# A change to a kernel

A Trainium2 kernel in raw Bass. Each change is traced through the code before it is run; then its result is given, and at the end why.

## The inputs

From the reference program:

~~~python
D_MODEL = 1024
BATCH = 1
SEQ = 512
DEPTH = 2
CHUNK = 64
N_MIXERS = 2
N_SSD_LAYERS = (DEPTH + 1) // 2
N_SWA_LAYERS = DEPTH // 2
EPS = 1e-6
D_FF = 4 * D_MODEL
SSD_HEAD_DIM = 64
SSD_INNER = (3 * D_MODEL) // 2
SSD_HEADS = SSD_INNER // SSD_HEAD_DIM
SSD_GROUPS = 4
SSD_STATE = 128
SSD_CONV = 4
SSD_GN = SSD_GROUPS * SSD_STATE
SSD_CONV_DIM = SSD_INNER + 2 * SSD_GN
SSD_IN = SSD_INNER + SSD_CONV_DIM + SSD_HEADS
SWA_HEAD_DIM = 64
SWA_Q_HEADS = D_MODEL // SWA_HEAD_DIM
SWA_KV_HEADS = 4
SWA_WINDOW = 128
SWA_WINDOW_CHUNKS = SWA_WINDOW // CHUNK
SWA_Q_WIDTH = SWA_Q_HEADS * SWA_HEAD_DIM
SWA_KV_WIDTH = SWA_KV_HEADS * SWA_HEAD_DIM
SWA_IN = SWA_Q_WIDTH + 2 * SWA_KV_WIDTH
MEM_TOKENS = 256
MEM_HEADS = 4
MEM_HEAD_DIM = 128
MEM_WIDTH = MEM_HEADS * MEM_HEAD_DIM
REL_BUCKETS = 32
REL_MAX_DIST = 128
kernel_name = "hybrid_ssd_swa_sink_memxattn_trunk"
~~~

The reference program's inputs, by name, type and shape:

~~~text
x: float32 [1, 512, 1024]
mem: float32 [1, 256, 1024]
ssd_w_in: float32 [1, 1024, 4632]
ssd_conv_w: float32 [1, 4, 2560]
ssd_conv_b: float32 [1, 2560]
ssd_dt_bias: float32 [1, 24]
ssd_A_log: float32 [1, 24]
ssd_D: float32 [1, 24]
ssd_gate_norm: float32 [1, 1536]
ssd_w_out: float32 [1, 2048, 1024]
swa_w_in: float32 [1, 1024, 2048]
swa_sinks: float32 [1, 16]
swa_w_out: float32 [1, 1536, 1024]
rel_bias: float32 [32, 16]
mem_norm: float32 [2, 1024]
w_mem_kv: float32 [2, 1024, 1024]
norm_mix_pre: float32 [2, 1024]
norm_mix_post: float32 [2, 1024]
norm_mlp_pre: float32 [2, 1024]
norm_mlp_post: float32 [2, 1024]
w_up: float32 [2, 1024, 4096]
w_down: float32 [2, 4096, 1024]
~~~

## The kernel

This version passes the check below. Parts that the changes do not touch are left out, as marked.

~~~python
import math
from contextlib import ExitStack
import numpy as np
import concourse.bass as bass
from concourse import mybir
F32 = mybir.dt.float32
F32R = mybir.dt.float32r
ALU = mybir.AluOpType
ACT = mybir.ActivationFunctionType
AX = mybir.AxisListType
P = 128
T, D, FF, M = 512, 1024, 4096, 256
KT, NT, MT = D // P, T // P, M // P
EPS = 1e-6
HD, SH, SG, SR = 64, 24, 4, 6
SI = SH * HD
XBC = SI + 2 * SG * P
TAPS = 4
C_DT, C_QM0 = SI + XBC, SI + XBC + SH
QH, KVH, CH = 16, 4, 64
NCH = T // CH
MH = 4
# ... lines 23 to 31 stand in the diff
B_QA, N_QA = 34, 28
B_Q1, N_Q1 = 35, 29
B_QB, N_QB = 36, 30
B_W1, N_W1 = 37, 31
# ... lines 36 to 42 stand in the diff
def bucket_onehot():
    rel = np.arange(-127, 65)
    n = np.abs(rel)
# ... lines 46 to 49 left out
def build(nc, a, out):
    ctx = ExitStack()
    with ctx:
        def sem(name):
            return ctx.enter_context(nc.semaphore(name))
        base = (nc.sbuf_base + 31) // 32 * 32
        ctx.enter_context(nc.sbuf_tensor("arena", [P, ARENA // 4], F32))
        pool = base + POOL
        at = [base]
        def put(name, shape, dt=F32, off=None):
            size = int(np.prod(shape[1:])) * 4
            where = at[0] if off is None else pool + int(off * 1024)
            assert where + size <= base + ARENA, name
            if off is None:
                at[0] += (size + 31) // 32 * 32
            return nc.alloc_sbuf_tensor_at(name, shape, dt, offset=where)
# ... lines 66 to 70 left out
        memKT = [put(f"memKT{i}", [P, MH, M]) for i in range(2)]
        memV = [put(f"memV{i}", [P, MT, MH * P]) for i in range(2)]
        ident = put("ident", [P, P])
        upper = put("upper", [P, P])
        after = put("after", [P, P])
# ... lines 76 to 79 left out
        small = put("small", [P, 14, NT * SH])
        msum = put("msum", [P, 4, 16])
        gsum = put("gsum", [P, 2, 16])
        sink_row = put("sink_row", [P, QH])
        sinkb = put("sinkb", [P, 2, 8])
        eps = put("eps", [P, 8])
# ... lines 86 to 93 stand in the diff
        mhi = [put("mhi0", [P, KT, M], F32R, 32), put("mhi1", [P, KT, M], F32R, 64)]
        mlo = [put("mlo0", [P, KT, M], F32R, 40), put("mlo1", [P, KT, M], F32R, 72)]
        sq0 = [put(f"sq0{i}", [P, T], F32, 48 + 2 * i) for i in range(2)]
        ub0 = [put(f"ub0{i}", [P, T], F32, 52 + 2 * i) for i in range(2)]
        rstd_m = put("rstd_m", [P, M], F32, 56)
        par_rows = put("par_rows", [P, 2, P], F32, 60)
        rb = put("rb", [NBUCKET, QH], F32, 61)
        onehot = put("onehot", [NBUCKET, REL], F32, 61.25)
        rel_t = put("rel_t", [QH, REL], F32, 62.25)
        sz = put("sz", [P, NT, 3, 512], F32, 0)
# ... lines 104 to 119 stand in the diff
        ysq = put("ysq", [P, SR * HD], F32, 104.5)
        state = put("state", [P, SH, HD], F32, 106)
        Btok = put("Btok", [P, SG, P], F32, 112)
        CBm = put("CBm", [P, SG, P], F32, 114)
# ... lines 124 to 133 stand in the diff
        ub = [put(f"ub{i}", [P, T], F32, 20 + 2 * i) for i in range(2)]
        rstd = put("rstd", [P, T], F32, 88)
        sqsum = put("sqsum", [P, T], F32, 90)
        hidhi = put("hidhi", [P, 4, 4, T], F32R, 24)
        hidlo = put("hidlo", [P, 4, 4, T], F32R, 56)
        kT = put("kT", [CH, KVH, T], F32, 0)
        V = put("V", [P, NT, KVH * CH], F32, 8)
        V2 = put("V2", [P, NT, KVH * CH], F32, 12)
        qmT1 = put("qmT1", [P, MH, T], F32, 16)
# ... lines 143 to 145 left out
        mp1 = [put(f"mp1{i}", [P, 2, M], F32, 108 + 2 * i) for i in range(2)]
        ymhi1 = put("ymhi1", [P, MH, T], F32R, 92)
# ... lines 148 to 151 left out
        bias = nc.alloc_sbuf_tensor_at("bias", [P, 8, P], F32, offset=kv_at)
# ... lines 153 to 161 left out
        G = [ctx.enter_context(nc.psum_tensor(f"G{i}", [P, 512], F32)) for i in range(4)]
        X = [ctx.enter_context(nc.psum_tensor(f"X{i}", [P, 512], F32)) for i in range(4)]
# ... lines 164 to 168 left out
        bank_free = [sem(f"bank_free{i}") for i in range(4)]
        mem_in, x_in, par_in, dtw_in, bc_in = (
# ... lines 171 to 178 left out
        h_ready = sem("h_ready")
        sq_ready, sq_used = sem("sq_ready"), sem("sq_used")
        hsq_ready, hsq_added = sem("hsq_ready"), sem("hsq_added")
        cmean_ready, croot_ready, diag_ready, rrow_ready = (
            sem(n) for n in ("cmean_ready", "croot_ready", "diag_ready", "rrow_ready"))
        rstd_ready = sem("rstd_ready")
        root_ready = sem("root_ready")
        u_ready, uhi_ready, ulo_ready = sem("u_ready"), sem("uhi_ready"), sem("ulo_ready")
# ... lines 187 to 193 stand in the diff
            sem(n) for n in ("s_tr", "s_xread", "s_bread", "s_cb", "s_cbm"))
        s_in, s_seg, s_exp, s_m = sem("s_in"), sem("s_seg"), sem("s_exp"), sem("s_m")
        s_xdec, s_st, s_state, s_decayed = (
            sem(n) for n in ("s_xdec", "s_st", "s_state", "s_decayed"))
        s_off, s_y, s_yread, s_gated, s_gsq = (
            sem(n) for n in ("s_off", "s_y", "s_yread", "s_gated", "s_gsq"))
        gate_root, gate_done = sem("gate_root"), sem("gate_done")
        y_tr, y_hi, y_lo = sem("y_tr"), sem("y_hi"), sem("y_lo")
        ma_s, ma_neg, ma_exp, ma_p, ma_tr, ma_pT, ma_o, ma_hi, ma_lo = (
            sem(n) for n in ("ma_s", "ma_neg", "ma_exp", "ma_p", "ma_tr", "ma_pT", "ma_o", "ma_hi", "ma_lo"))
# ... lines 204 to 210 left out
        def group_ready(eng, n, p_end, b):
            if b < 3:
                eng.wait_ge(out_ready, 3 * n + b + 1)
            else:
                eng.wait_ge(panel_done, p_end)
        block = ctx.enter_context(nc.Block())
        @block.sync
        def _(sp):
            def load(src, blk, q):
                if not (isinstance(blk, int) and 4 * blk + q < 2):
                    sp.wait_ge(lo_done, 4 * blk + q - 1)
                sp.dma_start(raw[q % 2][:, :, :], src).then_inc(raw_in[q % 2], 16)
            def view(w, c0, groups):
                return w[:, c0:c0 + 512 * groups].rearrange("(q k p) (j n) -> q j p k n", k=2, p=P, n=512)
            sp.dma_start(mem_tok[:, :, :], a["mem"][0].rearrange("(t p) d -> p t d", p=P)).then_inc(mem_in, 16)
            v = [view(a["w_mem_kv"][i], 0, 2) for i in range(2)]
            for q in range(2):
                load(v[0][q, 0], B_MEM, q)
            sp.dma_start(x_tok[:, :, :], a["x"][0].rearrange("(t p) d -> p t d", p=P)).then_inc(x_in, 16)
            for n in range(4):
# ... lines 231 to 236 stand in the diff
                    load(v[q, j], B_Z + j, q)
            v = view(a["ssd_w_in"][0], SI, G_X)
# ... lines 239 to 247 stand in the diff
                    load(v[q, j], B_W0 + 2 * j + q // 4, q % 4)
            def mlp(i, blk):
                up = view(a["w_up"][i], 0, 8)
                down = a["w_down"][i].rearrange("(f q k p) (j n) -> f q j p k n", f=2, q=8, k=2, n=512)
                for f in range(2):
                    with sp.Fori(0, 4) as j:
# ... lines 254 to 338 left out
        def _(act):
# ... lines 340 to 362 left out
            def ahead(blk, qs=range(4)):
                for q in qs:
                    hi(blk + (q + LOOK) // 4, (q + LOOK) % 4)
# ... lines 366 to 423 left out
            ahead(B_MEM + 2)
            u_hi(U0[1], uhi, ub0)
            mem_copy(1, 0)
            ahead(B_MEM + 3)
# ... lines 428 to 438 stand in the diff
                def x_copy(b):
                    group_ready(act, N_X + j, 4 * (B_X + j) + 4, b)
                    act.activation(xpad[b % 2][:, TAPS - 1:], G[b][:, :], ACT.Copy).then_inc(bank_free[b], 1)
                def x_tanh_of(b):
                    act.wait_ge(conv_ready, 4 * j + b + 1)
                    act.activation(tanh[b % 2][:, :], conv[b % 2][:, :], ACT.Tanh).then_inc(x_tanh, 1)
                x_copy(0)
                for b in range(1, 4):
# ... lines 447 to 463 stand in the diff
            def gate_square(u):
                c, g = divmod(u, SG)
                act.wait_ge(s_gated, u + 1)
                act.activation(ysq[:, :], sz_t[:, c, 384 * g:384 * g + 384], ACT.Square,
                               accum_out=gsum[:, 0, u:u + 1]).then_inc(s_gsq, 1)
            for c in range(NT):
# ... lines 470 to 474 left out
                for g in range(SG):
                    u = SG * c + g
                    for r in range(2):
# ... lines 478 to 480 left out
                        act.activation(Eseg[r][:, :, :], X[r][:, 0:384].rearrange("p (a n) -> p a n", a=3),
                                       ACT.Exp).then_inc(s_exp, 1)
# ... lines 483 to 486 left out
            for u in (14, 15):
                act.wait_ge(s_gsq, u)
                gate_square(u)
# ... lines 490 to 522 stand in the diff
                act.dma_start(bias[CH * s:CH * s + CH, :, :], rowsv[s][:, :, 0:P]).then_inc(bias_in, 16)
            for f in range(12):
                act.wait_ge(y_tr, f + 1)
                act.activation(y0hi[:, f, :], X[f % 2][:, :], ACT.Copy, scale=g_gate[:, f:f + 1]).then_inc(y_hi, 1)
# ... lines 527 to 594 left out
            def w_exp(u):
# ... lines 596 to 598 left out
                for r in range(4):
                    act.activation(sc[u % 2][:, r, 0:w], sc[u % 2][:, r, 0:w], ACT.Exp,
                                   bias=satt[:, 1, 4 * u + r:4 * u + r + 1],
                                   accum_out=satt[:, 3, 4 * u + r:4 * u + r + 1]).then_inc(a_exp, 1)
# ... lines 603 to 616 left out
            ahead(B_QA)
            ahead(B_Q1, (0,))
            w_exp(0)
            for u in range(7):
                ahead(B_Q1 + (u + 1) // 4, ((u + 1) % 4,))
# ... lines 622 to 631 stand in the diff
            pre_norm(4, g_mlp_pre[1])
            mlp(1, N_F1, B_F1)
            root_column(6)
            for k in range(0, KT, 2):
                act.wait_ge(o_tr, k + 1)
                act.activation(o_tok[:, :, P * k:P * k + P], G[k % 4][:, :].rearrange("p (t n) -> p t n", t=NT),
                               ACT.Copy).then_inc(o_copied[0], 1)
        @block.vector
        def _(dve):
            steps = [0]
            def link(ins):
                steps[0] += 1
                ins.then_inc(dve_step, 1)
                dve.wait_ge(dve_step, steps[0])
# ... lines 646 to 651 left out
            def ahead(blk, qs=range(4)):
                for q in qs:
                    lo(blk + (q + LOOK) // 4, (q + LOOK) % 4)
# ... lines 655 to 718 left out
            for k in range(KT):
                dve.wait_ge(tr_ready, 4 + k + 1)
                dve.tensor_copy(hT[:, k, :], X[1 + k % 3][:, :]).then_inc(h_ready, 1)
            ahead(B_MEM + 1)
            u_tiles(8, memT, g_mem[1], rstd_m[:, :], ub0, mhi[1], mlo[1])
            ahead(B_MEM + 2)
            dve.wait_ge(root_ready, 2)
            link(dve.reciprocal(rstd[:, :], rstd[:, :]))
            u_tiles(U0[1], hT, g_mix_pre[0], rstd[:, :], ub0, uhi, ulo)
            ahead(B_MEM + 3)
# ... lines 729 to 736 stand in the diff
                                             in1=G[b][:, :], op0=ALU.add, op1=ALU.mult).then_inc(bank_free[b], 1)
            for i in range(2):
                link(dve.memset(xpad[i][:, 0:TAPS - 1], 0.0))
            dve.wait_ge(rel_out, 16)
            with dve.Fori(0, G_X) as j:
                ahead(B_X + j)
                def convolve(b):
                    dve.wait_ge(bank_free[b], N_X + j + 1)
# ... lines 745 to 747 left out
                    for n, w in enumerate((2, 1, 0)):
                        dve.wait_ge(conv_step, 12 * j + 3 * b + n + 1)
                        dve.scalar_tensor_tensor(out=c, in0=x[:, w:w + T], scalar=conv_w[:, w, j, b:b + 1], in1=c,
                                                 op0=ALU.mult, op1=ALU.add).then_inc(conv_ready if w == 0 else conv_step, 1)
                def silu(b):
                    dve.wait_ge(x_tanh, 4 * j + b + 1)
                    dve.scalar_tensor_tensor(out=xbcT[:, j, b, :], in0=tanh[b % 2][:, :], scalar=1.0,
                                             in1=conv[b % 2][:, :], op0=ALU.add, op1=ALU.mult).then_inc(xbc_done, 1)
                    dve.wait_ge(xbc_done, 4 * j + b + 1)
                convolve(0)
                for b in range(1, 4):
# ... lines 759 to 798 stand in the diff
                for r in range(2):
                    dve.wait_ge(s_exp, 2 * u + r + 1)
                    if u >= 1:
                        dve.wait_ge(s_y, u)
                    dve.tensor_tensor(Mseg[r][:, :, :], Eseg[r][:, :, :],
                                      CBm[:, g:g + 1, :].to_broadcast([P, 3, P]), ALU.mult).then_inc(s_m, 1)
# ... lines 805 to 829 left out
            for c in range(NT):
# ... lines 831 to 834 left out
                for j in range(3):
# ... lines 836 to 840 left out
                    dve.tensor_tensor(yacc[:, hs, :], xv, bcast[:, 2, hs].unsqueeze(2).to_broadcast([P, 8, HD]),
                                      ALU.mult).then_inc(s_xread, 1)
                dve.wait_ge(s_xread, 6 * (c + 1))
                dve.wait_ge(s_cb, c + 1)
                dve.tensor_tensor(CBm[:, :, :], G[3][:, :].rearrange("p (g l) -> p g l", g=SG),
                                  upper[:, :].unsqueeze(1).to_broadcast([P, SG, P]), ALU.mult).then_inc(s_cbm, 1)
                dve.wait_ge(s_cbm, c + 1)
                masked(SG * c)
                for g in range(1, SG):
# ... lines 850 to 880 stand in the diff
                c, g = divmod(u, SG)
                zv = sz_t[:, c, 384 * g:384 * g + 384]
                dve.tensor_scalar(zv, zv, gsum[:, 1, u:u + 1], None, ALU.mult).then_inc(gate_done, 1)
            for f in range(12):
                dve.wait_ge(y_hi, f + 1)
                dve.scalar_tensor_tensor(out=y0lo[:, f, :], in0=X[f % 2][:, :], scalar=g_gate[:, f:f + 1],
# ... lines 887 to 1008 left out
            for u in range(7):
                ahead(B_Q1 + (u + 1) // 4, ((u + 1) % 4,))
                w_step(u)
                if u == 2:
                    for b in range(4):
                        group_ready(dve, N_Q1, 4 * B_Q1 + 4, b)
                        dve.scalar_tensor_tensor(out=qmT1[:, b, :], in0=G[b][:, :], scalar=float(P) ** -0.5,
                                                 in1=rstd[:, :], op0=ALU.mult, op1=ALU.mult).then_inc(bank_free[b], 1)
# ... lines 1017 to 1022 stand in the diff
            memory_lo(1, ymhi1, ymlo1, G, MH - 1)
            out_proj(B_W1, 6, 2)
# ... lines 1025 to 1027 left out
            for k in range(1, KT, 2):
# ... lines 1029 to 1032 left out
        def _(pe):
            def gemm(n, blk, panels, form, x_wait, q0=0, after_bank=None):
                for q in range(panels):
                    s = (q0 + q) % 4
                    pe.wait_ge(lo_done, 4 * blk + q0 + q + 1)
                    x_wait(2 * q)
                    x_wait(2 * q + 1)
                    for b in range(4):
                        if q == 0 and not (isinstance(n, int) and n == 0):
                            pe.wait_ge(bank_free[b], n)
                        for k in range(2):
                            kt = 2 * q + k
                            todo = form(b, s, k, kt)
                            for x, (o, st, mv, fresh) in enumerate(todo):
                                mm = pe.matmul(o, st, mv, start=(kt == 0 and fresh),
                                               stop=(q == panels - 1 and k == 1), skip_group_check=True)
                        if b == 3:
                            mm.then_inc(panel_done, 1)
                        elif q == panels - 1:
                            mm.then_inc(out_ready, 1)
                        if after_bank is not None:
                            after_bank(q, b)
            def weights_still(x_of):
                def form(b, s, k, kt):
                    xh, xl = x_of(kt)
                    cols = slice(P * b, P * b + P)
                    o = G[b][:, 0:xh.shape[1]]
                    return [(o, whi[s][:, k, cols], xh, True), (o, whi[s][:, k, cols], xl, False),
                            (o, wlo[s][:, k, cols], xh, False)]
                return form
            def x_still(hi_t, lo_t):
                def form(b, s, k, kt):
                    rows = slice(P * b, P * b + P)
                    return [(G[b][:, :], hi_t[:, kt, rows], whi[s][:, k, :], True),
                            (G[b][:, :], lo_t[:, kt, rows], whi[s][:, k, :], False),
                            (G[b][:, :], hi_t[:, kt, rows], wlo[s][:, k, :], False)]
                return form
# ... lines 1070 to 1090 left out
            def u_wait(c0):
                return lambda kt: pe.wait_ge(ulo_ready, c0 + kt + 1)
# ... lines 1093 to 1099 left out
            def mean_column(n):
                for t in range(NT):
                    mm = pe.matmul(X[0][:, t:t + 1], sqsum[:, P * t:P * t + P], mean[:, 0:1], start=True, stop=True)
# ... lines 1103 to 1112 left out
            def pre_mean(m):
                def after_bank(q, b):
                    if (q, b) == (2, 1):
                        pe.wait_ge(hsq_added, 7 * (m - 1))
                        mean_column(2 * m - 3)
                    if (q, b) == (3, 0):
                        pe.wait_ge(h_ready, 8 * m + 8)
                        root_row(2 * m - 3)
# ... lines 1121 to 1129 left out
            for j in range(4):
                for x in range(4):
                    k, t = 2 * j + x // 2, x % 2
                    tr = pe.transpose(G[j][:, P * x:P * x + P], mem_tok[:, t, P * k:P * k + P], ident[:, :])
# ... lines 1134 to 1137 left out
            for k in range(KT):
                if k == 2:
                    pe.wait_ge(rel_sb, 1)
                if k >= 3:
                    pe.wait_ge(h_ready, 8 + k - 2)
                for t in range(NT):
                    tr = pe.transpose(X[1 + k % 3][:, P * t:P * t + P], x_tok[:, t, P * k:P * k + P], ident[:, :])
                tr.then_inc(tr_ready, 1)
            mean_square(1, sq0, T)
# ... lines 1147 to 1169 stand in the diff
            def segments(u):
                for r in range(2):
                    pe.wait_ge(s_in, 2 * u + r + 1)
# ... lines 1173 to 1176 left out
            def unit(u):
# ... lines 1178 to 1192 left out
                for r in range(2):
                    pe.wait_ge(s_m, 2 * u + r + 1)
                    for x in range(3):
                        h = 3 * r + x
                        mm = pe.matmul(Ybank[g % 2][:, HD * h:HD * h + HD], Mseg[r][:, x, :], Xdt[:, SR * g + h, :],
                                       start=True, stop=True)
                mm.then_inc(s_y, 1)
            pe.wait_ge(xbc_done, 20)
            pe.wait_ge(cs_exp, 1)
            for c in range(NT):
# ... lines 1203 to 1209 stand in the diff
                        pe.wait_ge(s_cbm, c)
                    for x in range(4):
                        ct = 4 * j + x
                        tr = pe.transpose(G[j][:, P * x:P * x + P], xbc_t[:, ct, chunk], ident[:, :])
                    tr.then_inc(s_tr, 1)
                segments(SG * c)
                pe.wait_ge(s_bread, c + 1)
                for g in range(SG):
                    mm = pe.matmul(G[3][:, P * g:P * g + P], xbc_t[:, 12 + g, chunk], xbc_t[:, 16 + g, chunk],
                                   start=True, stop=True)
                mm.then_inc(s_cb, 1)
                pe.wait_ge(s_xread, 6 * (c + 1))
                for g in range(SG):
# ... lines 1223 to 1266 stand in the diff
                    pe.wait_ge(ma_exp, 16)
                if f >= 2:
                    pe.wait_ge(y_lo, f - 1)
                for t in range(NT):
                    tr = pe.transpose(X[f % 2][:, P * t:P * t + P], sz_t[:, t, P * f:P * f + P], ident[:, :])
                tr.then_inc(y_tr, 1)
# ... lines 1273 to 1303 left out
            def w_scores(u):
# ... lines 1305 to 1308 left out
                for r in range(4):
                    kv = (4 * hf + r) // 2
                    st = qT[:, 4 * hf + r, c, :, :].rearrange("p s q -> p (s q)")
# ... lines 1312 to 1315 left out
                    for to, n, keys in parts:
                        mm = pe.matmul(X[u % 2][:, P * r + to:P * r + to + n], st, kT[:, kv, keys],
                                       start=True, stop=True)
                mm.then_inc(a_s, 1)
            def w_values(u):
# ... lines 1321 to 1326 left out
                for g in range(2):
                    kv = 2 * hf + g
                    for s in range(2):
                        mm = pe.matmul(X[3][CH * s:CH * s + CH, P * g:P * g + P],
# ... lines 1331 to 1333 left out
            def w_transposes(u):
# ... lines 1335 to 1338 left out
                for r in range(4):
                    tr = pe.transpose(X[2][0:w, P * r:P * r + P], sc[u % 2][:, r, 0:w], ident[:, :])
                tr.then_inc(a_tr, 1)
            def behind(u0):
                def after_bank(q, b):
                    u = u0 + q
                    if u < 0:
                        if b == 3:
                            for x in range(4):
                                pe.wait_ge(bank_free[x], N_QA + 1)
                            w_scores(0)
                    elif b == 0:
                        w_scores(u + 1)
                    elif b == 1:
                        w_transposes(u)
                    elif b == 2 and u >= 1:
                        if u == 1:
                            pe.wait_ge(v2_done, 2)
                        w_values(u - 1)
                return after_bank
            gemm(N_Q1, B_Q1, 4, weights_still(u_of), u_wait(U0[3]), after_bank=behind(-1))
            gemm(N_QB, B_QB, 4, weights_still(u_of), u_wait(U0[3]), after_bank=behind(3))
            for u in range(7, 2 * NCH):
                if u == 7:
                    for b in range(4):
                        pe.wait_ge(bank_free[b], N_QB + 1)
                if u + 1 < 2 * NCH:
# ... lines 1366 to 1371 stand in the diff
            memory_values(1, mpT1, G, MH - 1)
            pe.wait_ge(ma_lo, 2 * MH)
            def y1_of(kt):
# ... lines 1375 to 1387 left out
            for k in range(KT):
# ... lines 1389 to 1391 left out
                for t in range(NT):
                    tr = pe.transpose(G[k % 4][:, P * t:P * t + P], hT[:, k, P * t:P * t + P], ident[:, :])
# ... lines 1394 to 1410 left out
~~~

## The check

Each version is built for the chip and then run in the instruction-level simulator with its race detector on. The run must end, and the outputs must be finite and agree with the reference within bounds. A version can fail by a data race, a semaphore race, a deadlock, NaN or inf, wrong values, a read of memory that it has not written, or a refusal by the build. The simulator fills memory that was never written with NaN and refuses most reads of bytes that still belong to an earlier tile. The race detector takes semaphore waits and drains, with what follows from them, as order. Queue order serves between TensorE's matmuls and transposes, except in the row-tile case below; on another engine it does not order a compute instruction's write after an earlier compute instruction's read, whatever the distance. It also counts as data races, when nothing orders them, two engines on one PSUM bank and 32-partition quadrant, reads included; two matmuls from different row tiles of one tiling mode into one bank and quadrant; and two Pool instructions in which different Q7 cores both read or both write the same 16 partitions, the cores being counted from each operand's start partition. A wait on an engine's compute instruction covers its earlier compute instructions. Most reads of SBUF or PSUM bytes last written under another tensor's name are refused, padding included.

## Change 1, to the kernel above

~~~diff
--- before.py
+++ after.py
@@ -23,9 +23,9 @@
 NBUCKET, REL = 32, 192
 LOOK = 3
 B_MEM, N_MEM = 0, 0
-B_Z, N_Z, G_Z = 4, 4, 3
-B_X, N_X, G_X = 7, 7, 5
-B_Q0, N_Q0 = 12, 12
+B_Q0, N_Q0 = 4, 4
+B_Z, N_Z, G_Z = 5, 5, 3
+B_X, N_X, G_X = 8, 8, 5
 B_W0, N_W0 = 13, 13
 B_F0, N_F0 = 17, 15
 B_KV, N_KV = 33, 27
@@ -36,7 +36,7 @@
 B_F1, N_F1 = 40, 33
 N_PANELS = 4 * (B_F1 + 16)
 ARENA = 211968
-POOL = 83968
+POOL = 83456
 R_RAW, R_ABS, R_E, R_1E, R_LN, R_E1, R_T, R_Q, R_DT, R_DA, R_CS, R_AFT, R_TOT, R_A = range(14)
 U0 = [0, 16, 24, 32, 40]
 S0 = [0, 8, 16, 24, 32]
@@ -86,8 +86,8 @@
         rcol = put("rcol", [P, 2, NT])
         bcast = put("bcast", [P, 3, SH])
         assert at[0] <= pool, at[0] - pool
-        uhi = put("uhi", [P, KT, T], F32R, 92)
-        ulo = put("ulo", [P, KT, T], F32R, 108)
+        uhi = put("uhi", [P, KT, T], F32R, 92.125)
+        ulo = put("ulo", [P, KT, T], F32R, 108.125)
         x_tok = put("x_tok", [P, NT, D], F32, 0)
         mem_tok = put("mem_tok", [P, MT, D], F32, 16)
         memT = put("memT", [P, KT, M], F32, 24)
@@ -104,16 +104,19 @@
         sz_t = sz[:, :, :, :].rearrange("p t a n -> p t (a n)")
         xbcT = put("xbcT", [P, G_X, 4, T], F32, 24)
         xbc_t = xbcT[:, :, :, :].rearrange("p j b t -> p (j b) t")
-        qmT0 = put("qmT0", [P, MH, T], F32, 64)
-        xpad = [put(f"xpad{i}", [P, TAPS - 1 + T], F32, 72 + 2.25 * i) for i in range(2)]
-        conv = [put(f"conv{i}", [P, T], F32, 76.5 + 2 * i) for i in range(2)]
-        tanh = [put(f"tanh{i}", [P, T], F32, 80.5 + 2 * i) for i in range(2)]
+        qmT0 = put("qmT0", [P, MH, T], F32, 24)
+        mp0 = [put(f"mp0{i}", [P, 2, M], F32, 32 + 2 * i) for i in range(2)]
+        mpT0 = [put(f"mpT0{i}", [P, MT, T], F32, 36 + 4 * i) for i in range(2)]
+        ymhi0 = put("ymhi0", [P, MH, T], F32R, 64)
+        ymlo0 = put("ymlo0", [P, MH, T], F32R, 72)
+        xpad = [put(f"xpad{i}", [P, TAPS - 1 + T], F32, 84 + 2.03125 * i) for i in range(2)]
+        conv = [put(f"conv{i}", [P, T], F32, 88.0625 + 2 * i) for i in range(2)]
+        tanh = [put(f"tanh{i}", [P, T], F32, 80 + 2 * i) for i in range(2)]
         dtw = put("dtw", [P, KT, SH], F32, 85)
         dthi = put("dthi", [P, KT, SH], F32R, 86)
         dtlo = put("dtlo", [P, KT, SH], F32R, 87)
-        ymhi0 = put("ymhi0", [P, MH, T], F32R, 72)
-        ymlo0 = put("ymlo0", [P, MH, T], F32R, 80)
-        Xdt = put("Xdt", [P, SH, HD], F32, 88)
+        dtT = put("dtT", [SH, T], F32, 88)
+        Xdt = put("Xdt", [P, SH, HD], F32, 80)
         yacc = put("yacc", [P, SH, HD], F32, 94)
         Xdec = [put(f"Xdec{i}", [P, SR, HD], F32, 100 + 1.5 * i) for i in range(2)]
         yoff = put("yoff", [P, SR, HD], F32, 103)
@@ -124,10 +127,8 @@
         Eseg = [put(f"Eseg{i}", [P, 3, P], F32, 116 + 1.5 * i) for i in range(2)]
         Mseg = [put(f"Mseg{i}", [P, 3, P], F32, 119 + 1.5 * i) for i in range(2)]
         seg_in = [put(f"seg_in{i}", [P, 3, P], F32, 122 + 1.5 * i) for i in range(2)]
-        mp0 = [put(f"mp0{i}", [P, 2, M], F32, 88 + 2 * i) for i in range(2)]
-        mpT0 = [put(f"mpT0{i}", [P, MT, T], F32, 94 + 4 * i) for i in range(2)]
         y0hi = put("y0hi", [P, 12, T], F32R, 24)
-        y0lo = put("y0lo", [P, 12, T], F32R, 48)
+        y0lo = put("y0lo", [P, 12, T], F32R, 94)
         outT = put("outT", [P, 2, 4, T], F32, 0)
         out_t = outT[:, :, :, :].rearrange("p j b t -> p (j b) t")
         sq = [put(f"sq{i}", [P, T], F32, 16 + 2 * i) for i in range(2)]
@@ -187,7 +188,8 @@
         psq_ready, psq_added = sem("psq_ready"), sem("psq_added")
         z_tanh, conv_step, conv_ready, x_tanh, xbc_done = (
             sem(n) for n in ("z_tanh", "conv_step", "conv_ready", "x_tanh", "xbc_done"))
-        dthi_done, dtlo_done, dt_mm = sem("dthi_done"), sem("dtlo_done"), sem("dt_mm")
+        dthi_done, dtlo_done, dt_mm, dt_copied, dt_tr = (
+            sem(n) for n in ("dthi_done", "dtlo_done", "dt_mm", "dt_copied", "dt_tr"))
         dt_act, dt_dve = sem("dt_act"), sem("dt_dve")
         cs_mm, cs_exp = sem("cs_mm"), sem("cs_exp")
         s_tr, s_xread, s_bread, s_cb, s_cbm = (
@@ -231,6 +233,9 @@
                 for q in range(4):
                     if 4 * n + q >= 2:
                         load(v[n // 2][q, n % 2], B_MEM + n, q)
+            v = view(a["ssd_w_in"][0], C_QM0, 1)
+            for q in range(4):
+                load(v[q, 0], B_Q0, q)
             v = view(a["ssd_w_in"][0], 0, G_Z)
             with sp.Fori(0, G_Z) as j:
                 for q in range(4):
@@ -239,9 +244,6 @@
             with sp.Fori(0, G_X) as j:
                 for q in range(4):
                     load(v[q, j], B_X + j, q)
-            v = view(a["ssd_w_in"][0], C_QM0, 1)
-            for q in range(4):
-                load(v[q, 0], B_Q0, q)
             v = view(a["ssd_w_out"][0], 0, 2)
             with sp.Fori(0, 2) as j:
                 for q in range(8):
@@ -428,11 +430,53 @@
             mem_copy(1, 1)
             act.wait_ge(dtw_in, 16)
             act.activation(dthi[:, :, :], dtw[:, :, :], ACT.Copy).then_inc(dthi_done, 1)
-            with act.Fori(0, G_Z) as j:
-                ahead(B_Z + j)
+            def memory_exp(i, mp, B, n):
+                act.wait_ge(ma_neg, 8 * i + n + 1)
+                if n >= 2:
+                    act.wait_ge(ma_tr, 8 * i + n - 1)
+                for t in range(2):
+                    j = 2 * n + t
+                    act.activation(mp[n % 2][:, t, :], B[n % 2][:, M * t:M * t + M], ACT.Exp,
+                                   bias=msum[:, 1, j:j + 1], accum_out=msum[:, 2, j:j + 1]).then_inc(ma_exp, 1)
+            def memory_step(i, mp, mpT, yh, B, n):
+                h, tp = divmod(n, 2)
+                act.wait_ge(ma_tr, 8 * i + n + 1)
+                act.activation(mpT[h % 2][:, :, 256 * tp:256 * tp + 256],
+                               B[2][:, :].rearrange("p (m n) -> p m n", m=MT), ACT.Copy).then_inc(ma_pT, 1)
+                if n + 1 < 2 * MH:
+                    memory_exp(i, mp, B, n + 1)
+                if tp == 0 and h >= 1:
+                    memory_out(i, yh, B, h - 1)
+            def memory_out(i, yh, B, h):
+                act.wait_ge(ma_o, 4 * i + h + 1)
+                act.activation(yh[:, h, :], B[3][:, :], ACT.Copy).then_inc(ma_hi, 1)
+            ahead(B_Q0)
+            for b in range(4):
+                group_ready(act, N_Q0, 4 * B_Q0 + 4, b)
+                act.activation(qmT0[:, b, :], G[b][:, :], ACT.Copy, scale=float(P) ** -0.5).then_inc(bank_free[b], 1)
+            for j in range(G_Z):
+                for q in range(4):
+                    ahead(B_Z + j, (q,))
+                    n = 4 * j + q - 2
+                    if n == -2:
+                        act.wait_ge(dt_mm, 1)
+                        act.activation(dtT[:, :], X[1][0:SH, :], ACT.Copy).then_inc(dt_copied, 1)
+                        act.wait_ge(bc_in, 48)
+                        act.activation(small[:, R_A, 0:SH], bcast[:, 1, :], ACT.Exp).then_inc(dt_act, 1)
+                        act.wait_ge(dt_dve, 2)
+                        act.activation(small[:, R_E, :], small[:, R_ABS, :], ACT.Exp, scale=-1.0).then_inc(dt_act, 1)
+                        act.wait_ge(dt_dve, 3)
+                        act.activation(small[:, R_LN, :], small[:, R_1E, :], ACT.Ln).then_inc(dt_act, 1)
+                    elif n == -1:
+                        memory_exp(0, mp0, X, 0)
+                    elif n < 2 * MH:
+                        memory_step(0, mp0, mpT0, ymhi0, X, n)
+                    elif n == 2 * MH:
+                        memory_out(0, ymhi0, X, MH - 1)
                 for b in range(4):
                     group_ready(act, N_Z + j, 4 * (B_Z + j) + 4, b)
-                    act.wait_ge(bank_free[(b + 2) % 4], N_Z + j + b // 2)
+                    if b >= 2 or j >= 1:
+                        act.wait_ge(bank_free[(b + 2) % 4], N_Z + j + b // 2)
                     act.activation(tanh[b % 2][:, :], G[b][:, :], ACT.Tanh, scale=0.5).then_inc(z_tanh, 1)
             with act.Fori(0, G_X) as j:
                 ahead(B_X + j)
@@ -447,17 +491,6 @@
                     x_copy(b)
                     x_tanh_of(b - 1)
                 x_tanh_of(3)
-            ahead(B_Q0, (0, 1))
-            act.wait_ge(bc_in, 48)
-            act.activation(small[:, R_A, 0:SH], bcast[:, 1, :], ACT.Exp).then_inc(dt_act, 1)
-            act.wait_ge(dt_dve, 2)
-            act.activation(small[:, R_E, :], small[:, R_ABS, :], ACT.Exp, scale=-1.0).then_inc(dt_act, 1)
-            act.wait_ge(dt_dve, 3)
-            act.activation(small[:, R_LN, :], small[:, R_1E, :], ACT.Ln).then_inc(dt_act, 1)
-            ahead(B_Q0, (2, 3))
-            for b in range(4):
-                group_ready(act, N_Q0, 4 * B_Q0 + 4, b)
-                act.activation(qmT0[:, b, :], G[b][:, :], ACT.Copy, scale=float(P) ** -0.5).then_inc(bank_free[b], 1)
             act.wait_ge(cs_mm, 3)
             act.activation(small[:, R_CS:R_TOT + 1, :],
                            X[1][:, 0:3 * NT * SH].rearrange("p (a n) -> p a n", a=3), ACT.Exp).then_inc(cs_exp, 1)
@@ -490,33 +523,6 @@
             act.wait_ge(s_gsq, 16)
             act.activation(gsum[:, 1, :], gsum[:, 0, :], ACT.Sqrt, bias=eps[:, 0:1],
                            scale=SG / SI).then_inc(gate_root, 1)
-            def memory_exp(i, mp, B, n):
-                act.wait_ge(ma_neg, 8 * i + n + 1)
-                if n >= 2:
-                    act.wait_ge(ma_tr, 8 * i + n - 1)
-                for t in range(2):
-                    j = 2 * n + t
-                    act.activation(mp[n % 2][:, t, :], B[n % 2][:, M * t:M * t + M], ACT.Exp,
-                                   bias=msum[:, 1, j:j + 1], accum_out=msum[:, 2, j:j + 1]).then_inc(ma_exp, 1)
-            def memory_step(i, mp, mpT, yh, B, n):
-                h, tp = divmod(n, 2)
-                if n == 0:
-                    memory_exp(i, mp, B, 0)
-                act.wait_ge(ma_tr, 8 * i + n + 1)
-                act.activation(mpT[h % 2][:, :, 256 * tp:256 * tp + 256],
-                               B[2][:, :].rearrange("p (m n) -> p m n", m=MT), ACT.Copy).then_inc(ma_pT, 1)
-                if n + 1 < 2 * MH:
-                    memory_exp(i, mp, B, n + 1)
-                if tp == 0 and h >= 1:
-                    memory_out(i, yh, B, h - 1)
-            def memory_out(i, yh, B, h):
-                act.wait_ge(ma_o, 4 * i + h + 1)
-                act.activation(yh[:, h, :], B[3][:, :], ACT.Copy).then_inc(ma_hi, 1)
-            def memory_end(i, yh, B):
-                memory_out(i, yh, B, MH - 1)
-            for n in range(2 * MH):
-                memory_step(0, mp0, mpT0, ymhi0, X, n)
-            memory_end(0, ymhi0, X)
             act.wait_ge(rel_out, 16)
             rowsv = skew[:, CH - 1:CH - 1 + CH * (REL - 1)].rearrange("(r s) (q n) -> s q r n", s=2, n=REL - 1)
             for s in range(2):
@@ -622,10 +628,12 @@
                 w_step(u)
             for u in range(7, 2 * NCH):
                 w_step(u)
+                if u == 7:
+                    memory_exp(1, mp1, G, 0)
                 if u < 2 * NCH - 1:
                     memory_step(1, mp1, mpT1, ymhi1, G, u - 7)
             w_out(2 * NCH - 1)
-            memory_end(1, ymhi1, G)
+            memory_out(1, ymhi1, G, MH - 1)
             out_proj(N_W1, B_W1, 6, 2)
             root_column(4)
             hi(B_F1, 3)
@@ -729,8 +737,72 @@
             dve.wait_ge(dthi_done, 1)
             dve.tensor_tensor(dtlo[:, :, :], dtw[:, :, :], dthi[:, :, :].bitcast(F32),
                               ALU.subtract).then_inc(dtlo_done, 1)
-            with dve.Fori(0, G_Z) as j:
-                ahead(B_Z + j)
+            n_dt = [0]
+            def dt_link(ins):
+                n_dt[0] += 1
+                ins.then_inc(dt_dve, 1)
+                dve.wait_ge(dt_dve, n_dt[0])
+            def row(r):
+                return small[:, r, :]
+            def by_tile(r):
+                return small[:, r, :].rearrange("p (t h) -> p t h", t=NT)
+            def head_row(v, n=NT):
+                return v.unsqueeze(1).to_broadcast([P, n, SH])
+            def softplus():
+                dve.wait_ge(dt_tr, 1)
+                dve.wait_ge(bc_in, 48)
+                dt_link(dve.tensor_tensor(by_tile(R_RAW), X[1][:, 0:NT * SH].rearrange("p (t h) -> p t h", t=NT),
+                                          head_row(bcast[:, 0, :]), ALU.add))
+                dt_link(dve.scalar_tensor_tensor(out=row(R_ABS), in0=row(R_RAW), scalar=-1.0, in1=row(R_RAW),
+                                                 op0=ALU.mult, op1=ALU.max))
+                dve.wait_ge(dt_act, 2)
+                dt_link(dve.tensor_scalar(row(R_1E), row(R_E), 1.0, None, ALU.add))
+                dt_link(dve.tensor_scalar(row(R_E1), row(R_1E), 1.0, None, ALU.subtract))
+                dt_link(dve.scalar_tensor_tensor(out=row(R_T), in0=row(R_E1), scalar=0.0, in1=row(R_E),
+                                                 op0=ALU.is_equal, op1=ALU.mult))
+                dt_link(dve.tensor_scalar(row(R_E1), row(R_E1), 1e-30, None, ALU.max))
+                dt_link(dve.reciprocal(row(R_Q), row(R_E1)))
+                dt_link(dve.tensor_tensor(row(R_Q), row(R_Q), row(R_E), ALU.mult))
+                dve.wait_ge(dt_act, 3)
+                dt_link(dve.tensor_tensor(row(R_Q), row(R_Q), row(R_LN), ALU.mult))
+                dt_link(dve.tensor_tensor(row(R_Q), row(R_Q), row(R_T), ALU.add))
+                dt_link(dve.scalar_tensor_tensor(out=row(R_DT), in0=row(R_RAW), scalar=0.0, in1=row(R_Q),
+                                                 op0=ALU.max, op1=ALU.add))
+                dt_link(dve.scalar_tensor_tensor(out=by_tile(R_DA), in0=by_tile(R_DT), scalar=-1.0,
+                                                 in1=head_row(small[:, R_A, 0:SH]), op0=ALU.mult, op1=ALU.mult))
+            def maxima(i, B, n):
+                j = 2 * n
+                dve.wait_ge(ma_s, 8 * i + n + 1)
+                link(dve.tensor_reduce(msum[:, 0, j:j + 2], B[n % 2][:, :].rearrange("p (t n) -> p t n", t=2),
+                                       AX.X, ALU.max))
+                dve.tensor_scalar(msum[:, 1, j:j + 2], msum[:, 0, j:j + 2], -1.0, None, ALU.mult).then_inc(ma_neg, 1)
+            def memory_lo(i, yh, yl, B, h):
+                dve.wait_ge(ma_hi, 4 * i + h + 1)
+                dve.tensor_tensor(yl[:, h, :], B[3][:, :], yh[:, h, :].bitcast(F32), ALU.subtract).then_inc(ma_lo, 1)
+            def memory_step(i, mp, yh, yl, B, n):
+                h, tp = divmod(n, 2)
+                j = 2 * n
+                dve.wait_ge(ma_exp, 16 * i + 2 * n + 2)
+                link(dve.reciprocal(msum[:, 3, j:j + 2], msum[:, 2, j:j + 2]))
+                dve.tensor_tensor(mp[tp][:, :, :], mp[tp][:, :, :],
+                                  msum[:, 3, j:j + 2].unsqueeze(2).to_broadcast([P, 2, M]), ALU.mult).then_inc(ma_p, 1)
+                if n + 1 < 2 * MH:
+                    maxima(i, B, n + 1)
+                if tp == 0 and h >= 1:
+                    memory_lo(i, yh, yl, B, h - 1)
+            ahead(B_Q0)
+            for j in range(G_Z):
+                for q in range(4):
+                    ahead(B_Z + j, (q,))
+                    n = 4 * j + q - 2
+                    if n == -2:
+                        softplus()
+                    elif n == -1:
+                        maxima(0, X, 0)
+                    elif n < 2 * MH:
+                        memory_step(0, mp0, ymhi0, ymlo0, X, n)
+                    elif n == 2 * MH:
+                        memory_lo(0, ymhi0, ymlo0, X, MH - 1)
                 for b in range(4):
                     dve.wait_ge(z_tanh, 4 * j + b + 1)
                     dve.scalar_tensor_tensor(out=sz[:, b, j, :], in0=tanh[b % 2][:, :], scalar=1.0,
@@ -759,40 +831,6 @@
                     convolve(b)
                     silu(b - 1)
                 silu(3)
-            ahead(B_Q0, (0, 1))
-            n_dt = [0]
-            def dt_link(ins):
-                n_dt[0] += 1
-                ins.then_inc(dt_dve, 1)
-                dve.wait_ge(dt_dve, n_dt[0])
-            def row(r):
-                return small[:, r, :]
-            def by_tile(r):
-                return small[:, r, :].rearrange("p (t h) -> p t h", t=NT)
-            def head_row(v, n=NT):
-                return v.unsqueeze(1).to_broadcast([P, n, SH])
-            dve.wait_ge(dt_mm, 1)
-            dve.wait_ge(bc_in, 48)
-            dt_link(dve.tensor_tensor(by_tile(R_RAW), X[0][:, 0:NT * SH].rearrange("p (t h) -> p t h", t=NT),
-                                      head_row(bcast[:, 0, :]), ALU.add))
-            dt_link(dve.scalar_tensor_tensor(out=row(R_ABS), in0=row(R_RAW), scalar=-1.0, in1=row(R_RAW),
-                                             op0=ALU.mult, op1=ALU.max))
-            dve.wait_ge(dt_act, 2)
-            dt_link(dve.tensor_scalar(row(R_1E), row(R_E), 1.0, None, ALU.add))
-            dt_link(dve.tensor_scalar(row(R_E1), row(R_1E), 1.0, None, ALU.subtract))
-            dt_link(dve.scalar_tensor_tensor(out=row(R_T), in0=row(R_E1), scalar=0.0, in1=row(R_E),
-                                             op0=ALU.is_equal, op1=ALU.mult))
-            dt_link(dve.tensor_scalar(row(R_E1), row(R_E1), 1e-30, None, ALU.max))
-            dt_link(dve.reciprocal(row(R_Q), row(R_E1)))
-            dt_link(dve.tensor_tensor(row(R_Q), row(R_Q), row(R_E), ALU.mult))
-            dve.wait_ge(dt_act, 3)
-            dt_link(dve.tensor_tensor(row(R_Q), row(R_Q), row(R_LN), ALU.mult))
-            dt_link(dve.tensor_tensor(row(R_Q), row(R_Q), row(R_T), ALU.add))
-            dt_link(dve.scalar_tensor_tensor(out=row(R_DT), in0=row(R_RAW), scalar=0.0, in1=row(R_Q),
-                                             op0=ALU.max, op1=ALU.add))
-            dt_link(dve.scalar_tensor_tensor(out=by_tile(R_DA), in0=by_tile(R_DT), scalar=-1.0,
-                                             in1=head_row(small[:, R_A, 0:SH]), op0=ALU.mult, op1=ALU.mult))
-            ahead(B_Q0, (2, 3))
             cs, dt = by_tile(R_CS), by_tile(R_DT)
             def masked(u):
                 g = u % SG
@@ -850,31 +888,6 @@
                     masked(SG * c + g)
                     finish(SG * c + g - 1)
                 finish(SG * c + SG - 1)
-            def maxima(i, B, n):
-                j = 2 * n
-                dve.wait_ge(ma_s, 8 * i + n + 1)
-                link(dve.tensor_reduce(msum[:, 0, j:j + 2], B[n % 2][:, :].rearrange("p (t n) -> p t n", t=2),
-                                       AX.X, ALU.max))
-                dve.tensor_scalar(msum[:, 1, j:j + 2], msum[:, 0, j:j + 2], -1.0, None, ALU.mult).then_inc(ma_neg, 1)
-            def memory_lo(i, yh, yl, B, h):
-                dve.wait_ge(ma_hi, 4 * i + h + 1)
-                dve.tensor_tensor(yl[:, h, :], B[3][:, :], yh[:, h, :].bitcast(F32), ALU.subtract).then_inc(ma_lo, 1)
-            def memory_step(i, mp, yh, yl, B, n):
-                h, tp = divmod(n, 2)
-                if n == 0:
-                    maxima(i, B, 0)
-                j = 2 * n
-                dve.wait_ge(ma_exp, 16 * i + 2 * n + 2)
-                link(dve.reciprocal(msum[:, 3, j:j + 2], msum[:, 2, j:j + 2]))
-                dve.tensor_tensor(mp[tp][:, :, :], mp[tp][:, :, :],
-                                  msum[:, 3, j:j + 2].unsqueeze(2).to_broadcast([P, 2, M]), ALU.mult).then_inc(ma_p, 1)
-                if n + 1 < 2 * MH:
-                    maxima(i, B, n + 1)
-                if tp == 0 and h >= 1:
-                    memory_lo(i, yh, yl, B, h - 1)
-            for n in range(2 * MH):
-                memory_step(0, mp0, ymhi0, ymlo0, X, n)
-            memory_lo(0, ymhi0, ymlo0, X, MH - 1)
             dve.wait_ge(gate_root, 1)
             link(dve.reciprocal(gsum[:, 1, :], gsum[:, 1, :]))
             for u in range(4 * SG):
@@ -1017,6 +1030,8 @@
             queries(N_QB, B_QB, 1)
             for u in range(7, 2 * NCH):
                 w_step(u)
+                if u == 7:
+                    maxima(1, G, 0)
                 if u < 2 * NCH - 1:
                     memory_step(1, mp1, ymhi1, ymlo1, G, u - 7)
             w_lo(2 * NCH - 1)
@@ -1147,23 +1162,70 @@
             gemm(N_MEM + 1, B_MEM + 1, 4, x_still_mem(mhi[0], mlo[0]), u_wait(0))
             gemm(N_MEM + 2, B_MEM + 2, 4, weights_still(lambda kt: (mhi[1][:, kt, :], mlo[1][:, kt, :])), u_wait(8))
             gemm(N_MEM + 3, B_MEM + 3, 4, x_still_mem(mhi[1], mlo[1]), u_wait(8))
-            with pe.Fori(0, G_Z) as j:
-                gemm(N_Z + j, B_Z + j, 4, x_still(uhi, ulo), u_wait(U0[1]))
+            def memory_scores(i, q, B, n):
+                h, tp = divmod(n, 2)
+                if n >= 2:
+                    pe.wait_ge(ma_exp, 16 * i + 2 * n - 2)
+                for t in range(2):
+                    rows = slice(P * (2 * tp + t), P * (2 * tp + t) + P)
+                    mm = pe.matmul(B[tp][:, M * t:M * t + M], q[:, h, rows], memKT[i][:, h, :],
+                                   start=True, stop=True)
+                mm.then_inc(ma_s, 1)
+            def memory_values(i, mpT, B, h):
+                pe.wait_ge(ma_pT, 8 * i + 2 * h + 2)
+                if 4 * i + h >= 1:
+                    pe.wait_ge(ma_lo, 4 * i + h)
+                for mt in range(MT):
+                    mm = pe.matmul(B[3][:, :], memV[i][:, mt, P * h:P * h + P], mpT[h % 2][:, mt, :],
+                                   start=(mt == 0), stop=(mt == MT - 1))
+                mm.then_inc(ma_o, 1)
+            def memory_step(i, mp, mpT, q, B, n):
+                h, tp = divmod(n, 2)
+                if n + 1 < 2 * MH:
+                    memory_scores(i, q, B, n + 1)
+                pe.wait_ge(ma_p, 8 * i + n + 1)
+                if 8 * i + n >= 1:
+                    pe.wait_ge(ma_pT, 8 * i + n)
+                for mt in range(MT):
+                    for t in range(2):
+                        tr = pe.transpose(B[2][:, 256 * mt + P * t:256 * mt + P * t + P],
+                                          mp[tp][:, t, P * mt:P * mt + P], ident[:, :])
+                tr.then_inc(ma_tr, 1)
+                if tp == 0 and h >= 1:
+                    memory_values(i, mpT, B, h - 1)
+            gemm(N_Q0, B_Q0, 4, weights_still(u_of), u_wait(U0[1]))
             pe.wait_ge(dtlo_done, 1)
-            pe.wait_ge(root_ready, 2)
-            for t in range(NT):
-                rows = slice(P * t, P * t + P)
-                for k in range(KT):
-                    for x, (st, mv) in enumerate(((uhi, dthi), (ulo, dthi), (uhi, dtlo))):
-                        mm = pe.matmul(X[0][:, SH * t:SH * t + SH], st[:, k, rows], mv[:, k, :],
-                                       start=(k == 0 and x == 0), stop=(k == KT - 1 and x == 2))
+            pe.wait_ge(h_ready, 16)
+            for k in range(KT):
+                for x, (st, mv) in enumerate(((dthi, uhi), (dthi, ulo), (dtlo, uhi))):
+                    mm = pe.matmul(X[1][0:SH, :], st[:, k, :], mv[:, k, :],
+                                   start=(k == 0 and x == 0), stop=(k == KT - 1 and x == 2))
             mm.then_inc(dt_mm, 1)
+            def z_behind(j):
+                def after_bank(q, b):
+                    n = 4 * j + q - 2
+                    if n == -2 and b == 1:
+                        pe.wait_ge(dt_copied, 1)
+                        for t in range(NT):
+                            tr = pe.transpose(X[1][:, SH * t:SH * t + SH], dtT[:, P * t:P * t + P],
+                                              ident[0:SH, 0:SH])
+                        tr.then_inc(dt_tr, 1)
+                    elif n == -1 and b == 0:
+                        for x in range(4):
+                            pe.wait_ge(bank_free[x], N_Q0 + 1)
+                        pe.wait_ge(dt_dve, 1)
+                        memory_scores(0, qmT0, X, 0)
+                    elif 0 <= n < 2 * MH and b == 1:
+                        memory_step(0, mp0, mpT0, qmT0, X, n)
+                    elif n == 2 * MH and b == 1:
+                        memory_values(0, mpT0, X, MH - 1)
+                return after_bank
+            for j in range(G_Z):
+                gemm(N_Z + j, B_Z + j, 4, x_still(uhi, ulo), u_wait(U0[1]), after_bank=z_behind(j))
             with pe.Fori(0, G_X) as j:
                 gemm(N_X + j, B_X + j, 4, weights_still(u_of), u_wait(U0[1]))
-            gemm(N_Q0, B_Q0, 4, weights_still(u_of), u_wait(U0[1]))
             pe.wait_ge(consts, 5)
             pe.wait_ge(dt_dve, 12)
-            pe.wait_ge(h_ready, 16)
             for x, st in enumerate((upper, after, ones)):
                 pe.matmul(X[1][:, NT * SH * x:NT * SH * (x + 1)], st[:, :], small[:, R_DA, :],
                           start=True, stop=True).then_inc(cs_mm, 1)
@@ -1203,7 +1265,7 @@
                 chunk = slice(P * c, P * c + P)
                 for j in range(4):
                     if c == 0:
-                        pe.wait_ge(bank_free[j], N_Q0 + 1)
+                        pe.wait_ge(bank_free[j], N_X + G_X)
                     elif j == 0:
                         pe.wait_ge(s_state, SG * c)
                         pe.wait_ge(s_yread, SG * c)
@@ -1223,44 +1285,8 @@
                     if g + 1 < SG:
                         segments(SG * c + g + 1)
                     unit(SG * c + g)
-            def memory_scores(i, q, B, n):
-                h, tp = divmod(n, 2)
-                if n >= 2:
-                    pe.wait_ge(ma_exp, 16 * i + 2 * n - 2)
-                for t in range(2):
-                    rows = slice(P * (2 * tp + t), P * (2 * tp + t) + P)
-                    mm = pe.matmul(B[tp][:, M * t:M * t + M], q[:, h, rows], memKT[i][:, h, :],
-                                   start=True, stop=True)
-                mm.then_inc(ma_s, 1)
-            def memory_values(i, mpT, B, h):
-                pe.wait_ge(ma_pT, 8 * i + 2 * h + 2)
-                if 4 * i + h >= 1:
-                    pe.wait_ge(ma_lo, 4 * i + h)
-                for mt in range(MT):
-                    mm = pe.matmul(B[3][:, :], memV[i][:, mt, P * h:P * h + P], mpT[h % 2][:, mt, :],
-                                   start=(mt == 0), stop=(mt == MT - 1))
-                mm.then_inc(ma_o, 1)
-            def memory_step(i, mp, mpT, q, B, n):
-                h, tp = divmod(n, 2)
-                if n == 0:
-                    memory_scores(i, q, B, 0)
-                if n + 1 < 2 * MH:
-                    memory_scores(i, q, B, n + 1)
-                pe.wait_ge(ma_p, 8 * i + n + 1)
-                if 8 * i + n >= 1:
-                    pe.wait_ge(ma_pT, 8 * i + n)
-                for mt in range(MT):
-                    for t in range(2):
-                        tr = pe.transpose(B[2][:, 256 * mt + P * t:256 * mt + P * t + P],
-                                          mp[tp][:, t, P * mt:P * mt + P], ident[:, :])
-                tr.then_inc(ma_tr, 1)
-                if tp == 0 and h >= 1:
-                    memory_values(i, mpT, B, h - 1)
             pe.wait_ge(s_exp, 32)
             pe.wait_ge(s_yread, 16)
-            for n in range(2 * MH):
-                memory_step(0, mp0, mpT0, qmT0, X, n)
-            memory_values(0, mpT0, X, MH - 1)
             for f in range(12):
                 if f == 0:
                     pe.wait_ge(gate_done, 16)
@@ -1366,6 +1392,8 @@
                     w_scores(u + 1)
                 w_transposes(u)
                 w_values(u - 1)
+                if u == 7:
+                    memory_scores(1, qmT1, G, 0)
                 if u < 2 * NCH - 1:
                     memory_step(1, mp1, mpT1, qmT1, G, u - 7)
             w_values(2 * NCH - 1)
~~~

### Trace

1. Hunks in order.
- Constants: Q0 becomes block 4 and group 4, Z 5..7, X 8..12. POOL drops by 512 B.
- Layout: `uhi`/`ulo` move by 0.125 KiB. `qmT0`, `mp0`, `mpT0` go into the `xbcT` range. `ymhi0`, `ymlo0`, `xpad`, `conv`, `tanh`, `Xdt`, `y0lo` move, and `dtT` is new.
- Semaphores: `dt_copied`, `dt_tr` added.
- SP: Q0 loads come before Z.
- ACT, DVE: Z loop unrolled, softplus and layer-0 memory attention inside it; the old places are removed. Layer 1 calls step 0's exp, maxima and scores at `u == 7`.
- PE: dt product transposed into X[1][0:24]; memory work placed behind the Z panels; first SSD bank wait becomes `N_X + G_X`.

2. Space. The pool is 211968 - 83456 = 128512 B = 125.5 KiB. `seg_in` ends at 125 and `ulo` at 124.125. Whether `at[0] <= pool` still holds after losing 512 B depends on omitted `put` lines, so the total cannot be formed.

3. Static overlaps, in KiB. `tanh` is 80..84. `xpad0` is 84..86.012 (2060 B), and `xpad1` 86.031..88.043. `conv` is 88.0625..92.0625, below `uhi` at 92.125. That closes conv against a live `uhi`.

4. Panel counts. Q0 is panels 16..19, Z 20..31, X 32..51, W0 from 52. `ahead(B_MEM + 3)` makes 15..18, `ahead(B_Q0)` 19..22, Z j=0 q=0 makes 23, and Z j=2 q=3 makes 34. X makes 35..54, and W0's ahead begins at 55. SP loads in the same order. No panel is skipped or doubled.

5. Bank counts. Memory groups leave `bank_free` at 4, Q0 at 5, Z at 8, X at 13. `N_X + G_X` = 13 matches. ACT's z wait at j=0, b=2 is `bank_free[0] >= 6`, met by DVE's multiply of z tile 0, which also frees `tanh[0]`. At j=1, b=0 it is `bank_free[2] >= 6`, the reader of `tanh[0]` for b=2. At j=0, b<2, `tanh` has no earlier z reader. Increments by different engines are separated by the PE group between them.

6. The dt path. X[1] was last read by DVE's hT copies; `pe.wait_ge(h_ready, 16)` orders that. The product has stationary [128,24] and moving [128,512], giving [24,512], one bank. ACT copies to `dtT`, and PE waits `dt_copied` before overwriting X[1] with four transposes of [24,128] using `ident[0:SH, 0:SH]`, output [128,24]. The shapes agree. DVE waits `dt_tr`. The K=24 transposes use a smaller row tile than the full matmuls: does any X[1] pair rely on queue order? Before them stands `dt_copied`; after them PE waits `dt_dve` 1, which follows `dt_tr`. Both sides have a semaphore.

7. Is `dtT` at 88..90 over a live `rstd`? DVE read `rstd` in `u_tiles`; PE needed all `ulo_ready` for Q0, and ACT waits `dt_mm`. Ordered. `xpad1`'s tail and `conv0` later cover `dtT`: DVE has waited `dt_tr`, and ACT has waited `dt_dve` 2, which follows it. The memsets over `dthi` also come after `dt_tr`, which follows the dt matmuls on PE.

8. First trips of the interleave. PE panel 20, hook b=1, waits `dt_copied`. ACT at q=0 first makes panel 23, needing Q0 finished only, then copies. DVE makes lo 23 and runs softplus; `dt_act` 1,2,3 and `dt_dve` 2,3 alternate without a cycle. Panel 21, b=0: `bank_free` 5 and `dt_dve` 1 hold, scores(0) go to X[0]. DVE maxima(0), ACT exp(0). Panel 22, b=1: scores(1) to X[1], wait `ma_p` 1, which DVE gives after `ma_exp` 2. ACT at q=2 needs panel_done 22, already reached before the hook in panel 22. Panel 23: scores(2) waits `ma_exp` 2, `ma_p` 2 needs `ma_exp` 4 from ACT's step 0. Closed.

9. Middle trip: j=1, q=0, n=2. PE needs `bank_free` 6 on G[0] and G[1]; ACT and DVE finish z tiles of group 5 first, whose matmuls are complete. Both then make panel 27, needing panel_done 24, present. PE's hook waits `ma_p` 3 and, in values(0), `ma_pT` 2. ACT's step 1 gave the latter. `memory_out(0)` waits `ma_o` 1, then `memory_lo(0)`. No engine waits on a later item of the others.

10. Last trip: n=7 is j=2, q=1; n=8 is q=2, where values(3) waits `ma_pT` 8 and `ma_lo` 3, the latter from n=6. n=9 matches no branch. All eight steps and four heads run once.

11. Banks in the interleave. Scores(n) waits `ma_exp` 2n-2, after maxima(n-2) through `ma_neg`. X[2] is guarded by `ma_pT`, X[3] by ACT then DVE through `ma_hi` and `ma_lo`. The Trainium skill makes two readers of one bank and quadrant a collision; ACT and DVE reads of the same X bank are chained by `ma_neg` or `ma_hi`. The cs matmuls write X[1] after PE's `ma_pT` 8, which covers ACT's exp(7).

12. Reused SBUF. `qmT0` lands on `memT`, `mp0` and `mpT0` on `mhi0`/`mlo0`, `ymhi0`/`ymlo0` on `mhi1`/`mlo1`: ACT writes after a Q0 group wait, later than PE's memory gemms. `xbcT` overwrites `qmT0` and `mpT0` in X: DVE's silu follows ACT's copy of an X group, which follows PE's values(3). `mpT[0]` rewritten at n=4 waits `ma_tr` 5, covering values(0) issued in step 2. `mp[n % 2]` waits `ma_tr`.

13. `Xdt` at 80..86 covers `tanh` and `xpad0`. Transposes wait `xbc_done` 20, after the last silu, and the x data it needs comes through `s_tr`. The exact Xdt writer is omitted; it needs transposed x, hence this order.

14. `y0lo` at 94..118 covers yacc through Eseg. DVE writes after `y_hi`, thus after `y_tr`, and PE's earlier SSD reads. ACT's `ysq` is before `gate_root`, and yacc readers are before `s_gated`. The next `uhi` write needs the complete W0 result through the norm, so PE has finished `y0lo`. `ymhi0`/`ymlo0` at 64..80 stay untouched by the SSD buffers printed. The stale `ma_exp` 16 wait is met.

15. Layer 1: the `u == 7` calls keep the former order on each of three engines. A remaining question is whether an omitted layer-1 buffer sits between 124 and 124.125 while `ulo` is live; those lines are left out and nothing printed shows one.

16. Weighing. Every printed count and reuse closes. The riskiest new access is the X[1] reuse for dt, closed by `pe.wait_ge(dt_copied, 1)` and `pe.wait_ge(dt_dve, 1)`. What remains is the unseen persistent total and omitted offsets. The forecast is a pass.

Verdict before the run: it passes the check (chance of passing: 82 in 100).

### Result

The version passed the check.

## Why change 1 passed

A near version read memory that it had not written, or went out of bounds:

~~~text
RuntimeError: Attempt to read data for sbuf tensor ymhi0_103 (id: 61) accessed memory that's potentially conflicting with
  - y0lo_131 (line 65, 
~~~

From that version to this one:

~~~diff
--- before.py
+++ after.py
@@ -109,13 +109,13 @@
         mpT0 = [put(f"mpT0{i}", [P, MT, T], F32, 36 + 4 * i) for i in range(2)]
         ymhi0 = put("ymhi0", [P, MH, T], F32R, 64)
-        ymlo0 = put("ymlo0", [P, MH, T], F32R, 84.0625)
-        xpad = [put(f"xpad{i}", [P, TAPS - 1 + T], F32, 72 + 2.03125 * i) for i in range(2)]
-        conv = [put(f"conv{i}", [P, T], F32, 76.0625 + 2 * i) for i in range(2)]
-        tanh = [put(f"tanh{i}", [P, T], F32, 80.0625 + 2 * i) for i in range(2)]
+        ymlo0 = put("ymlo0", [P, MH, T], F32R, 72)
+        xpad = [put(f"xpad{i}", [P, TAPS - 1 + T], F32, 84 + 2.03125 * i) for i in range(2)]
+        conv = [put(f"conv{i}", [P, T], F32, 88.0625 + 2 * i) for i in range(2)]
+        tanh = [put(f"tanh{i}", [P, T], F32, 80 + 2 * i) for i in range(2)]
         dtw = put("dtw", [P, KT, SH], F32, 85)
         dthi = put("dthi", [P, KT, SH], F32R, 86)
         dtlo = put("dtlo", [P, KT, SH], F32R, 87)
         dtT = put("dtT", [SH, T], F32, 88)
-        Xdt = put("Xdt", [P, SH, HD], F32, 72)
+        Xdt = put("Xdt", [P, SH, HD], F32, 80)
         yacc = put("yacc", [P, SH, HD], F32, 94)
         Xdec = [put(f"Xdec{i}", [P, SR, HD], F32, 100 + 1.5 * i) for i in range(2)]
@@ -129,5 +129,5 @@
         seg_in = [put(f"seg_in{i}", [P, 3, P], F32, 122 + 1.5 * i) for i in range(2)]
         y0hi = put("y0hi", [P, 12, T], F32R, 24)
-        y0lo = put("y0lo", [P, 12, T], F32R, 48)
+        y0lo = put("y0lo", [P, 12, T], F32R, 94)
         outT = put("outT", [P, 2, 4, T], F32, 0)
         out_t = outT[:, :, :, :].rearrange("p j b t -> p (j b) t")
~~~

The easiest place to break is the lifetime of the early layer-0 memory result. Change 1 computes `ymhi0` and `ymlo0` behind the Z panels, so they must survive the X panels, the SSD scan and the building of `y0hi` and `y0lo`.

`put("ymhi0", [P, MH, T], F32R, 64)` occupies 64 to 72 KiB and `ymlo0` 72 to 80. `xbcT` ends at 64, `tanh` and `Xdt` start at 80, and `y0hi` is 24 to 48. `y0lo` has 12 x 512 x 4 = 24576 B. The line `put("y0lo", [P, 12, T], F32R, 94)` therefore covers 94 to 118 and keeps it off `ymhi0`.

The near version had `y0lo` at 48, covering 48 to 72 and all of `ymhi0`. The DVE writes `y0lo` after `ymhi0` was complete. The later read, likely the output-projection matmul, whose operand form is left out, was refused: "Attempt to read data for sbuf tensor ymhi0_103", conflicting with "y0lo_131".

The deciding rule is the check's: most reads of bytes last written under another tensor's name are refused. The kernel before the change was protected by `ymhi0` at 72, just past `y0lo`'s end. At 94 to 118, `y0lo` covers `yacc` through part of `Eseg`, whose use is over after the scan.

The trace in hindsight. The forecast was right. Step 14 decided it: `y0lo` at 94..118 and `ymhi0`/`ymlo0` at 64..80 are its right ranges. It never set the two side by side, and step 16 ranked X[1] as riskiest, not this overlay.

Step 12 is false in "ACT writes after a Q0 group wait" for all the named buffers: `ymlo0` is written by the DVE in `memory_lo`, after `ma_hi`.

Steps 2, 13, 14 and 15 rest on left-out lines. For this version the pass settles the persistent total of step 2 and, in the simulator, the `Xdt` writer and the layer-1 overlays. A chip run of this version: not run.

To carry over. When a change computes a result earlier and holds it across later phases, list every fixed-offset buffer written between its production and its last read, with sizes in bytes, and compare each range with the result's.
